# A change to a kernel

A Trainium2 kernel in raw Bass. Each change is traced through the code before it is run; then its result is given, and at the end why.

## The inputs

From the reference program:

~~~python
D_MODEL = 1024
BATCH = 1
SEQ = 256
DEPTH = 2
N_MIXERS = 4
HEAD_DIM = 64
N_HEADS = D_MODEL // HEAD_DIM
ROPE_THETA = 10000.0
RMS_EPS = 1e-6
NEG_INF = -1e30
ATTN_QBLOCK = 128
MOBA_BLOCK = 256
MOBA_TOPK = 3
MOBA_QCHUNK = 32
MLA_HEADS = N_HEADS
MLA_Q_LORA = 3 * D_MODEL // 8
MLA_KV_LORA = D_MODEL // 4
MLA_NOPE = HEAD_DIM
MLA_ROPE = HEAD_DIM // 2
MLA_V = HEAD_DIM
DIL_GROUPS = ((128, 1), (512, 4), (2048, 16))
DIL_HEADS = N_HEADS
DIL_BLOCK = 128
SB_HEADS = N_HEADS
SB_QBLOCK = 128
D_FF = ((8 * D_MODEL // 3 + 255) // 256) * 256
CONV_WIDTH = 3
CHUNK = 64
N_MIXERS_2 = 2
POOL_WINDOWS = (2, 4, 8, 16)
POOL_GROUPS = len(POOL_WINDOWS)
POOL_GW = D_MODEL // POOL_GROUPS
N_HEADS_2 = 16
HEAD_DIM_2 = D_MODEL // N_HEADS_2
LEFT_CHUNKS = 8
BAND_CHUNKS = LEFT_CHUNKS + 1
BAND = BAND_CHUNKS * CHUNK
REL_CLIP = 256
D_FF_2 = 2816
CONV_W = 3
N_A = (DEPTH + 1) // 2
N_B = DEPTH // 2
EPS = 1e-6
_drawn_inputs = setup_inputs
def setup_inputs(seed=0):
    out = dict(first_inputs(seed))
    for name, value in second_inputs(seed + 1).items():
        if name != "x":
            out[name + "_2"] = value
    return out
def setup_inputs(seed=0):
    import zlib
    import numpy as np
    out = dict(_drawn_inputs(seed))
    spreads = {}
    factors = {'norm_mix': 4.531,
     'b_q_norm': 8.0,
     'b_kv_norm': 8.0,
     'ffn_conv_b': 3.134,
     'mix_norm_2': 3.622,
     'ffn_norm_2': 3.356,
     'pool_b_2': 2.757,
     'attn_q_norm_2': 8.0,
     'attn_k_norm_2': 8.0,
     'attn_rel_bias_2': 5.712,
     'ffn_conv_b_2': 4.837}
    for name, (base, spread) in spreads.items():
        noise = np.random.default_rng([zlib.crc32(name.encode()), seed]).standard_normal(out[name].shape)
        drawn = base * np.exp(spread * noise) if base else spread * noise
        out[name] = jnp.asarray(drawn.astype(out[name].dtype))
    for name, factor in factors.items():
        out[name] = (out[name] * factor).astype(out[name].dtype)
    return out
~~~

## The kernel

This version passes the check below. Parts that the changes do not touch are left out, as marked.

~~~python
from contextlib import ExitStack
import numpy as np
import concourse.bass as bass
from concourse import mybir
F32 = mybir.dt.float32
F32R = mybir.dt.float32r
I32 = mybir.dt.int32
ALU = mybir.AluOpType
ACT = mybir.ActivationFunctionType
AX_X = mybir.AxisListType.X
S, D, KD = 256, 1024, 8
NF = 22
# ... lines 13 to 79 left out
def build(nc, dram, out):
    plan, first = unit_plan()
    N_UNITS = len(plan)
    with ExitStack() as ctx:
# ... lines 84 to 110 left out
        s_tp, s_pt, s_av, s_oh, s_ol = sem("s_tp"), sem("s_pt"), sem("s_av"), sem("s_oh"), sem("s_ol")
# ... lines 112 to 125 left out
        xx, xx_on = (x_mem[:, at:at + 2 * KD * S].rearrange("p (k w s) -> p k w s", k=KD, w=2) for at in (0, 56))
# ... lines 127 to 150 left out
        ox = sb("ox", [128, KD, 2, S], F32R, att_mem)
# ... lines 152 to 177 left out
        bank = [two_banks[i // 2][:, i % 2, :] for i in range(4)]
# ... lines 179 to 204 left out
        def unit(n):
            _, _, nk, w = plan[n]
            r = n % RING
            at = place(n)
            return (whi[r][:, at].rearrange("p (k n) -> p k n", k=nk),
                    wlo[r][:, at].rearrange("p (k n) -> p k n", k=nk))
        def place(n):
            _, _, nk, w = plan[n]
            on = 8 if first[DD] <= n < first[DD] + 12 else 0
            return slice(on, on + nk * w)
# ... lines 215 to 238 left out
        HALVES = ((0, slice(0, 128)), (1, slice(128, 384)))
# ... lines 240 to 252 left out
        def n_pair(s, j):
            return 8 * MIX[s] + j + 1
# ... lines 255 to 268 left out
        def av_bank(s, j):
            if s == B:
                return bk(s, 3)
            return bk(s, {A: (1, 3, 3, 2), DD: (3, 1, 3, 2)}[s][j // 2])
        def sync_program(e):
# ... lines 274 to 277 left out
            def load_bias(g):
# ... lines 279 to 281 left out
                elif g >= 2:
                    e.wait_ge(s_msk, n_pair(DD, 2 * (g - 2) + 1))
# ... lines 284 to 287 left out
            def load_quarter(n, q):
                at = slice(512 * q, 512 * q + 512)
                e.dma_start(raw[n][:, at], dram["a_first"][n, q]).then_inc(s_first[n][q], 16)
# ... lines 291 to 323 left out
        def tensor_program(e):
# ... lines 325 to 345 left out
            def across(n, b, k, a, kk, start, stop):
                wh, wl = unit(n)
                po = b[:, :].rearrange("p (m s) -> p m s", m=2)
                for m in range(2):
                    sl = slice(m * 128, (m + 1) * 128)
# ... lines 351 to 353 left out
            def block_wide(n, po, m, k, a, kk, start, stop):
                wh, wl = unit(n)
                sl = slice(m * 128, (m + 1) * 128)
# ... lines 357 to 461 left out
            def scores(s, j, heads):
                if j == 0:
                    e.wait_ge(s_rc, COL[s])
                elif j >= 2:
                    e.wait_ge(s_pt, n_pair(s, j - 2))
# ... lines 467 to 472 left out
            def transposes(s, j):
                e.wait_ge(s_nrm, n_pair(s, j))
                if s == B:
                    e.wait_ge(*((s_pt, n_pair(s, j - 1)) if j else (s_qre, 2)))
# ... lines 477 to 482 left out
            def values(s, j):
                b = av_bank(s, j)[:, 256 * (j % 2):256 * (j % 2) + 256]
                e.wait_ge(s_pt, n_pair(s, j))
                if s == B:
                    if j == 0:
                        e.wait_ge(s_ve, 4)
                    elif j % 2 == 0:
                        e.wait_ge(s_ol, n_pair(s, j - 1))
# ... lines 491 to 498 left out
                for h, q, c in ((0, 0, 0), (0, 1, 1), (1, 1, 2)):
                    for a in range(2):
                        o = slice(64 * a, 64 * a + 64)
                        col = slice((2 * j + a) * 64, (2 * j + a) * 64 + 64)
                        last = e.matmul(b[o, q * 128:(q + 1) * 128], vv[:, h, col], pt[:, a, c * 128:(c + 1) * 128],
                                        start=(h == 0), stop=(c != 1), skip_group_check=True)
                last.then_inc(s_av, 1)
            def project_01(s, u, ks):
                for k in ks:
# ... lines 508 to 510 left out
                    e.wait_ge(s_ol, n_pair(s, k))
                    for c in range(2):
                        last = across(u + c, bk(s, c), k, ox, k, k == 0, k == KD - 1)
                        if k == KD - 1:
                            last.then_inc(s_used, 1)
            def project(s, u, c, ks):
                if ks[0] == 0:
                    weights_here(u + c)
                    if s == B and c == 2:
                        e.wait_ge(s_msk, n_pair(s, 7))
                    else:
                        e.wait_ge(s_pt, n_pair(s, 4 + c))
                for k in ks:
                    last = across_wide(u + c, out_banks(c), k, ox, k, k == 0, k == KD - 1)
                if ks[-1] == KD - 1:
                    last.then_inc(s_used, 1)
            def heads_mixer(s):
# ... lines 528 to 536 left out
                def high(i, h, k):
# ... lines 538 to 546 left out
                    sl = slice(h * 128, (h + 1) * 128)
# ... lines 548 to 550 left out
                def low(i, h, k):
# ... lines 552 to 558 left out
                    sl = slice(h * 128, (h + 1) * 128)
                    return e.matmul(slot_bank(s, i, h)[:, :], x_of(s)[:, k, 0, sl], wl[:, k % 4, :], start=False,
                                    stop=k == KD - 1, skip_group_check=True)
                def high_high(i, h, k, at=slice(0, 512)):
                    wh, _ = unit(u + 2 * i + k // 4)
                    e.matmul(slot_bank(s, i, h)[:, at], x_of(s)[:, k, 0, h * 128:(h + 1) * 128], wh[:, k % 4, at],
                             start=k == 0, stop=False, skip_group_check=True)
                def low_high(i, h, k, at=slice(0, 512)):
                    wh, _ = unit(u + 2 * i + k // 4)
                    e.matmul(slot_bank(s, i, h)[:, at], x_of(s)[:, k, 1, h * 128:(h + 1) * 128], wh[:, k % 4, at],
                             start=False, stop=False, skip_group_check=True)
                def high_low(i, h, k, at=slice(0, 512)):
                    _, wl = unit(u + 2 * i + k // 4)
                    return e.matmul(slot_bank(s, i, h)[:, at], x_of(s)[:, k, 0, h * 128:(h + 1) * 128], wl[:, k % 4, at],
                                    start=False, stop=k == KD - 1, skip_group_check=True)
                LEFT, RIGHT = slice(0, 256), slice(256, 512)
# ... lines 575 to 656 left out
                def quarter(i, h, part):
# ... lines 658 to 660 left out
                    if part == 0:
# ... lines 662 to 667 left out
                        if s == A and i >= 4 and h == 1:
                            e.wait_ge(s_ol, n_pair(s, 2 * i - 7))
# ... lines 670 to 682 left out
                def turn_over(g):
                    e.wait_ge(s_ng, g + 1)
                    for q in range(2):
                        b = turn_bank(s, g, q)
                        if q == 1 and g >= 2:
                            e.wait_ge(s_ol, n_pair(s, 2 * g - 3))
                        for c in range(2):
                            at = q * 256 + c * 128
                            for h in range(2):
                                last = e.transpose(b[:, c * 256 + h * 128:c * 256 + (h + 1) * 128],
                                                   nkq[:, h, at:at + 128], ident)
# ... lines 694 to 700 left out
                def four_scores(g):
                    e.wait_ge(s_nat, n_kh(g, 1))
                    if g:
                        e.wait_ge(s_pt, n_pair(s, 2 * g - 1))
                    q, k = qT[g % 2], kT[g % 2]
                    for c in range(2):
                        for q0, k1 in ((0, 128), (128, 256)):
                            for t in range(4):
                                p = slice(32 * t, 32 * t + 32)
# ... lines 710 to 808 left out
            def latent_mixer():
                s = B
                u = first[B]
                def latent_half(i, h):
# ... lines 813 to 816 left out
                    sl = slice(h * 128, (h + 1) * 128)
# ... lines 818 to 848 left out
                def channels(n, b, col, nk, kk, at, parts=(0, 1)):
                    wh, wl = unit(n)
                    po = b[:, :].rearrange("p (m s) -> p m s", m=2)
                    for m in parts:
                        sl = slice(col + m * 128, col + (m + 1) * 128)
                        for k in range(nk):
                            last = three(po[:, m, :], wh[:, k, sl], wl[:, k, sl], ox[:, kk + k, 0, :],
                                         ox[:, kk + k, 1, :], m == 0 and k == 0, k == nk - 1)
# ... lines 857 to 866 left out
                def value_block(h, c):
                    n = u + 5 + 3 * c
                    wh, wl = unit(n)
                    sl = slice(h * 128, (h + 1) * 128)
# ... lines 871 to 876 left out
                    for k in range(2):
                        last = three(bk(s, 2 + h)[:, :], ox[:, 6 + k, 0, sl], ox[:, 6 + k, 1, sl], wh[:, k, :],
                                     wl[:, k, :], k == 0, k == 1)
                    last.then_inc(s_used if h == 1 else s_vp, 1)
                def query_rope(h):
                    n = u + 6
                    wh, wl = unit(n)
                    sl = slice(h * 128, (h + 1) * 128)
# ... lines 885 to 888 left out
                    for k in range(3):
                        last = three(bk(s, h)[:, :], ox[:, 3 + k, 0, sl], ox[:, 3 + k, 1, sl], wh[:, k, :], wl[:, k, :],
# ... lines 891 to 900 left out
                def turn_query_rope():
                    e.wait_ge(s_rope, 2)
                    for b in range(4):
                        for h in range(2):
                            at = (b % 2) * 256 + h * 128
                            last = e.transpose(TB[:, b // 2, at:at + 128], qrn[:, h, b * 128:(b + 1) * 128], ident)
                        if b % 2:
                            last.then_inc(s_qrt, 1)
                def group_scores(g):
# ... lines 910 to 915 left out
                    for j in (2 * g, 2 * g + 1):
                        if g:
                            e.wait_ge(s_msk, n_pair(s, j - 2))
                        for q0, q1, k1 in blocks:
                            for a in range(2):
                                p = slice(64 * a, 64 * a + 64)
                                e.matmul(score_banks(s, j)[:, a, q0:q0 + k1], qn[p, j, q0:q1], kn[p, j, 0:k1],
                                         start=(q0 == 0), stop=False, skip_group_check=True)
                    for q0, q1, k1 in blocks:
                        for t in range(4):
                            p = slice(32 * t, 32 * t + 32)
# ... lines 927 to 929 left out
                def rows(c, *ks):
                    for k in ks:
                        if k == 0:
                            weights_here(u + 10 + c)
                            e.wait_ge(*((s_qne, 4) if c == 0 else (s_msk, n_pair(s, 7))))
                        e.wait_ge(s_ol, n_pair(s, k))
                        last = across(u + 10 + c, out_bank(s, c), k, ox, k, k == 0, k == KD - 1)
# ... lines 937 to 999 left out
            def pool_mixer():
# ... lines 1001 to 1017 left out
                def linear(g):
# ... lines 1019 to 1021 left out
                    for k in (2 * g, 2 * g + 1):
                        x_here(s, k)
                        for h in range(2):
                            sl = slice(h * 128, (h + 1) * 128)
# ... lines 1026 to 1035 left out
                for g in range(NG):
                    b = bk(s, g)
                    e.wait_ge(s_zz, g + 1)
                    for m in range(2):
                        ch = slice(g * 256 + m * 128, g * 256 + (m + 1) * 128)
# ... lines 1041 to 1053 left out
        def scalar_program(e):
# ... lines 1055 to 1058 left out
            def hi(n):
# ... lines 1060 to 1065 left out
                e.activation(whi[n % RING][:, place(n)], raw[n % RAW][:, 0:nk * w], ACT.Copy).then_inc(s_hi, 1)
            def split_x(s, k):
                e.activation(x_of(s)[:, k, 0, :], xT[:, k, :], ACT.Copy, scale=gain_of(s, k)).then_inc(s_xh, 1)
# ... lines 1069 to 1118 left out
                        split_x(s, 6 + m)
            def high_sums(s):
                e.wait_ge(s_fs, LAYER[s] + 1)
                e.activation(sx[:, 0, :], ssum[:, 0, :], ACT.Copy).then_inc(s_sh, 1)
            def ffn(s, func):
                u = first[s]
                L = LAYER[s]
                cw = lambda tap, f: vcol("conv_w", (L * 3 + tap) * NF + f)
                cb = lambda f: vcol("conv_b", L * NF + f)
                def finish(i):
                    e.wait_ge(s_hb, n_ff(s, i))
                    e.activation(hx[:, 2 * i:2 * i + 2, 0, :], hb[:, :, :], ACT.Copy).then_inc(s_hh, 1)
                for i in range(11):
                    g, ct = gp[i % 2], cts[i % 2]
                    e.wait_ge(s_used, u + 2 * i + 1)
                    e.activation(g[:, :, 2:S + 2], ffn_banks(s, 2 * i)[:, :, 256:512], ACT.Copy).then_inc(s_gl, 1)
                    if i:
                        finish(i - 1)
                    e.wait_ge(s_gr, n_ff(s, i))
                    for m in range(2):
                        e.activation(ct[:, m, :], g[:, m, 0:S], ACT.Identity, scale=cw(0, 2 * i + m),
                                     bias=cb(2 * i + m)).then_inc(s_tap, 1)
                    hi(u + 2 * i + 5)
                    e.wait_ge(s_used, u + 2 * i + 2)
                    e.activation(ubs[i % 2][:, :, :], ffn_banks(s, 2 * i + 1)[:, :, 256:512], ACT.Copy).then_inc(s_ul, 1)
                    e.wait_ge(s_conv, n_ff(s, i))
                    e.activation(ct[:, :, :], ct[:, :, :], func).then_inc(s_act, 1)
                    hi(u + 2 * i + 6)
                finish(10)
                def halves(c):
                    m = 1 if c == 3 else 2
                    e.activation(rtmp[:, 0:m, :], ffn_banks(s, 2 + c)[:, 0:m, 256:512], ACT.Copy).then_inc(s_rl, 1)
                for q in range(9):
                    hi(u + 22 + q + 5)
                    if q % 3 == 2:
                        if s == F3 and q > 2:
                            e.wait_ge(s_res, n_res(s, q // 3 - 1))
                        e.wait_ge(s_used, u + 22 + q + 1)
                        halves(q // 3)
                        if s != F3:
                            next_input(s + 1, q // 3)
                if s == F3:
                    e.wait_ge(s_res, n_res(s, 2))
                e.wait_ge(s_half, L + 1)
                halves(3)
                if s != F3:
                    last_input(s + 1)
                    hi(u + 38)
            def exp_table():
                e.activation(small[:, 0, 8:9], ident[:, 0:1], ACT.Exp)
            def exponentials(s, j):
                sc, low, lsum = scs[j % 4], stat(1, j), stat(2, j)
                e.wait_ge(s_msk, n_pair(s, j))
                for a in range(2):
                    for h, sl in HALVES:
                        last = e.activation(sc[:, a, sl], sc[:, a, sl], ACT.Exp, scale=-1.0,
                                            bias=low[:, 2 * h + a:2 * h + a + 1],
                                            accum_out=lsum[:, 2 * h + a:2 * h + a + 1])
                last.then_inc(s_exp, 1)
            def weights_turned(s, j):
                e.wait_ge(s_tp, n_pair(s, j))
                if j >= 2:
                    e.wait_ge(s_av, n_pair(s, j - 2))
                e.activation(pts[j % 2][:, :, :], turned_banks(s, j)[:, :, 0:384],
                             ACT.Copy).then_inc(s_pt, 1)
            def outputs_hi(s, j):
# ... lines 1185 to 1190 stand in the diff
                    split_x(s + 1, 2 * c)
                    split_x(s + 1, 2 * c + 1)
                hi(u + 5)
                split_pair(0)
                split_pair(1)
                squares(s + 1, 0)
                squares(s + 1, 1)
                hi(u + 6)
                split_pair(2)
                squares(s + 1, 2)
                split_pair(3)
                squares(s + 1, 3)
                high_sums(s + 1)
                hi(u + 7)
                hi(u + 8)
            def heads_mixer(s):
                u = first[s]
                def half_here(i, h):
                    if h == 0:
                        e.wait_ge(s_h0, n_h0(s, i))
                    else:
                        e.wait_ge(s_used, u + 2 * i + 2)
                def natural(g, h):
                    half_here(KQ_SLOT[g], h)
                    e.wait_ge(s_rc, COL[s])
                    if g:
                        e.wait_ge(s_turn, n_turn(s, 2 * g - 1))
                    e.activation(nkq[:, h, :], slot_bank(s, KQ_SLOT[g], h)[:, :], ACT.Copy,
                                 scale=rcol[:, h:h + 1]).then_inc(s_cp, 1)
                    e.wait_ge(s_cp, n_kh(g, h))
                    if g:
                        e.wait_ge(s_hsq, g)
                    e.activation(hsq[:, h, :], nkq[:, h, :], ACT.Square).then_inc(s_ac, 1)
                def value(p, h):
                    half_here(V_SLOT[p], h)
                    e.wait_ge(s_rc, COL[s])
                    e.activation(vv[:, h, p * 512:(p + 1) * 512], slot_bank(s, V_SLOT[p], h)[:, :], ACT.Copy,
                                 scale=rcol[:, h:h + 1]).then_inc(s_vv, 1)
                def turned_over(g):
                    for part, t in ((1, kT), (0, qT)):
                        dst = t[g % 2]
                        e.wait_ge(s_turn, n_turn(s, 2 * g + 1 - part))
                        if g >= 2:
                            e.wait_ge(s_sc, n_pair(s, 2 * (g - 2) + 1))
                        kw = {"scale": (small[:, 10, 0:1] if part == 0 else vcol("k_norm", 0))}
                        e.activation(dst[:, :, :].rearrange("p c s -> p (c s)"),
                                     turn_bank(s, g, 1 - part)[:, :], ACT.Copy, **kw).then_inc(s_te, 1)
                if s == A:
                    hi(u + 5)
                    value(0, 0)
                    value(0, 1)
                    hi(u + 6)
                    hi(u + 7)
                    hi(u + 8)
                    exponentials(s, 0)
                    exponentials(s, 1)
                    hi(u + 9)
                    weights_turned(s, 0)
                    weights_turned(s, 1)
                    hi(u + 10)
                    outputs_hi(s, 0)
                    hi(u + 11)
                    exponentials(s, 2)
                    exponentials(s, 3)
                    hi(u + 12)
                    weights_turned(s, 2)
                    weights_turned(s, 3)
                    outputs_hi(s, 2)
# ... lines 1259 to 1267 left out
                    outputs_hi(s, 4)
# ... lines 1269 to 1273 left out
                    outputs_hi(s, 6)
                    e.wait_ge(s_vec, 16)
                else:
                    e.activation(small[:, 10, 0:1], vcol("q_norm", 0), ACT.Copy, scale=0.125)
# ... lines 1278 to 1298 left out
                    outputs_hi(s, 0)
# ... lines 1300 to 1309 left out
                    outputs_hi(s, 2)
# ... lines 1311 to 1318 left out
                    outputs_hi(s, 4)
# ... lines 1320 to 1324 left out
                    outputs_hi(s, 6)
                mixer_end(s, u + 12)
            def latent_mixer():
# ... lines 1328 to 1345 left out
                def latents_kv():
                    for h in range(2):
                        e.activation(krn[:, h, :], bk(s, h)[:, 256:288], ACT.Copy,
                                     scale=rcol[:, h:h + 1]).then_inc(s_kr, 1)
                    e.wait_ge(s_ly, 1)
                    for h in range(2):
                        e.activation(cc[:, h, 384:640], bk(s, h)[:, 0:256], ACT.Copy,
                                     scale=ly[:, 2 + h:3 + h]).then_inc(s_cc, 1)
                def latents_q():
                    e.wait_ge(s_ly, 2)
                    for h in range(2):
                        e.activation(cc[:, h, 0:384], bk(s, 2 + h)[:, 0:384], ACT.Copy,
                                     scale=ly[:, h:h + 1]).then_inc(s_cc, 1)
                LT = [TB[:, 0, 0:256], TB[:, 1, 0:256], SB[:, 1, 0:256]]
                def latent_hi(t, c):
                    gain = vcol("b_q_norm", c) if c < 3 else vcol("b_kv_norm", c - 3)
                    e.wait_ge(s_lt, t + 1)
                    e.activation(ox[:, 3 + c, 0, :], LT[t % 3], ACT.Copy, scale=gain).then_inc(s_ch, 1)
                def key_rope():
                    e.wait_ge(s_lt, 3)
                    e.activation(krt[:, :], LT[2], ACT.Copy).then_inc(s_krt, 1)
                def keys(b):
                    if b < 3:
                        e.wait_ge(s_kn, b + 1)
                    else:
                        e.wait_ge(s_used, u + 5)
                    e.activation(kn[:, 2 * b:2 * b + 2, :].rearrange("p c s -> p (c s)"), bk(s, b % 2)[:, :],
                                 ACT.Copy).then_inc(s_kne, 1)
                def value_block(h, c):
                    if h == 1:
                        e.wait_ge(s_used, u + 6 + 3 * c)
                    else:
                        e.wait_ge(s_vp, c + 1)
                    e.activation(vv[:, h, c * 512:(c + 1) * 512], bk(s, 2 + h)[:, :],
                                 ACT.Copy).then_inc(s_ve, 1)
                def queries(b):
                    if b % 2:
                        e.wait_ge(s_used, u + 8 + 2 * (b // 2))
                    else:
                        e.wait_ge(s_qn, b // 2 + 1)
                    e.activation(qn[:, 2 * b:2 * b + 2, :].rearrange("p c s -> p (c s)"),
                                 bk(s, (2, 3, 2, 2)[b])[:, :], ACT.Copy).then_inc(s_qne, 1)
                def query_rope(q):
                    e.wait_ge(s_qrt, q + 1)
                    e.activation(qr[:, 2 * q:2 * q + 2, :].rearrange("p c s -> p (c s)"), TB[:, q, :],
                                 ACT.Copy).then_inc(s_qre, 1)
                hi(u + 5)
                exp_table()
                squares_kv(0)
                squares_kv(1)
                hi(u + 6)
                latents_kv()
                latent_hi(0, 3)
                latent_hi(1, 4)
                squares_q(0)
                key_rope()
                squares_q(1)
                keys(0)
                keys(1)
                latents_q()
                keys(2)
                latent_hi(3, 0)
                latent_hi(4, 1)
                latent_hi(5, 2)
                keys(3)
                hi(u + 7)
                hi(u + 8)
                value_block(0, 0)
                value_block(1, 0)
                hi(u + 9)
                queries(0)
                hi(u + 10)
                queries(1)
                query_rope(0)
                query_rope(1)
                hi(u + 11)
                value_block(0, 1)
                exponentials(s, 0)
                queries(2)
                exponentials(s, 1)
                weights_turned(s, 0)
                exponentials(s, 2)
                value_block(1, 1)
                weights_turned(s, 1)
                exponentials(s, 3)
                outputs_hi(s, 0)
                queries(3)
                weights_turned(s, 2)
# ... lines 1434 to 1440 stand in the diff
                exponentials(s, 7)
                outputs_hi(s, 4)
                weights_turned(s, 6)
                hi(u + 12)
                weights_turned(s, 7)
                hi(u + 13)
                outputs_hi(s, 6)
                hi(u + 14)
                mixer_end(s, u + 10)
            def pool_mixer():
                s = POOL
                u = first[s]
                e.wait_ge(s_rc, COL[s])
                for g in range(NG):
                    b = bk(s, g)
                    if g < 3:
                        e.wait_ge(s_pp, g + 1)
                    else:
                        e.wait_ge(s_used, u + 1)
                    for h in range(2):
                        last = e.activation(zz[:, h, g * 256:(g + 1) * 256], b[:, h * 256:(h + 1) * 256], ACT.Copy,
                                            scale=ra[:, 2 + h:3 + h])
                    last.then_inc(s_zz, 1)
                def average(k):
                    g, m = k // 2, k % 2
                    e.wait_ge(s_zw, g + 1)
                    done = e.activation(pu[:, k, :], bk(s, g)[:, m * 256:(m + 1) * 256], ACT.Identity,
                                        scale=vcol("pool_scale", k), bias=bs[:, k:k + 1])
                    if m == 1:
                        done.then_inc(s_uu, 1)
                def averages(g):
                    average(2 * g)
                    average(2 * g + 1)
                def split_pair(g):
                    e.wait_ge(s_res, n_res(s, g))
                    split_x(F2, 2 * g)
                    split_x(F2, 2 * g + 1)
                averages(0)
                average(2)
                split_pair(0)
                average(3)
                squares(F2, 0)
                split_pair(1)
                averages(2)
                squares(F2, 1)
                split_pair(2)
                averages(3)
                squares(F2, 2)
                split_pair(3)
                squares(F2, 3)
                high_sums(F2)
                hi(u + 5)
            def hi_quarter(n, q):
                at = slice(512 * q, 512 * q + 512)
                e.wait_ge(s_first[n][q], 16)
                last = e.activation(whi[n][:, at], raw[n][:, at], ACT.Copy)
                last.then_inc(s_hi if q == 3 else s_hq, 1)
            e.dma_start(raw[0][:, 0:512], dram["a_first"][0, 0]).then_inc(s_first[0][0], 16)
            e.wait_ge(s_ones, 1)
            e.activation(small[:, 0, 8:9], ones[:, 0:1], ACT.Exp)
            for k in range(KD):
                e.wait_ge(s_x[k if k < 2 else k // 2 + 1], 16)
                split_x(A, k)
                hi_quarter(k // 4, k % 4)
                if k == 1:
                    squares(A, 0)
# ... lines 1507 to 1513 left out
            for part in range(2):
                for h in range(2):
                    last = e.activation(sx[:, part, h * 128:(h + 1) * 128], ident, ACT.Copy,
# ... lines 1517 to 1528 left out
        def vector_program(e):
# ... lines 1530 to 1535 left out
            def lo(n):
# ... lines 1537 to 1540 left out
                e.tensor_tensor(wlo[n % RING][:, place(n)], raw[n % RAW][:, 0:nk * w],
                                whi[n % RING][:, place(n)].bitcast(F32), ALU.subtract).then_inc(s_lo, 1)
            def split_x(s, k):
                e.wait_ge(s_xh, n_x(s, k))
                e.scalar_tensor_tensor(out=x_of(s)[:, k, 1, :], in0=xT[:, k, :], scalar=gain_of(s, k),
                                       in1=x_of(s)[:, k, 0, :].bitcast(F32), op0=ALU.mult,
                                       op1=ALU.subtract).then_inc(s_xl, 1)
# ... lines 1548 to 1587 left out
            def low_sums(s):
                e.wait_ge(s_sh, LAYER[s] + 1)
                e.tensor_tensor(sx[:, 1, :], ssum[:, 0, :], sx[:, 0, :].bitcast(F32), ALU.subtract).then_inc(s_hs, 1)
# ... lines 1591 to 1596 left out
            def norm_parts(s, col):
# ... lines 1598 to 1600 left out
                e.tensor_tensor(rr[:, 1, 0:2], col, rr[:, 0, 0:2].bitcast(F32), ALU.subtract).then_inc(s_rr, 1)
# ... lines 1602 to 1663 left out
            def ffn(s):
# ... lines 1665 to 1679 left out
                def low(i):
                    e.wait_ge(s_hh, n_ff(s, i))
                    e.tensor_tensor(hx[:, 2 * i:2 * i + 2, 1, :], hb[:, :, :],
                                    hx[:, 2 * i:2 * i + 2, 0, :].bitcast(F32), ALU.subtract).then_inc(s_hl, 1)
# ... lines 1684 to 1704 left out
                        kept(e.scalar_tensor_tensor(out=ct[:, m, :], in0=g[:, m, 1:S + 1], scalar=cw(1, 2 * i + m),
                                                    in1=ct[:, m, :], op0=ALU.mult, op1=ALU.add))
                    for m in range(2):
                        e.wait_ge(s_dv, own["n"] - 1 + m)
                        last = e.scalar_tensor_tensor(out=ct[:, m, :], in0=g[:, m, 2:S + 2], scalar=cw(2, 2 * i + m),
                                                      in1=ct[:, m, :], op0=ALU.mult, op1=ALU.add)
                    last.then_inc(s_conv, 1)
                    e.wait_ge(s_ul, n_ff(s, i))
                    summed = e.tensor_tensor(ub[:, :, :], ffn_banks(s, 2 * i + 1)[:, :, 0:256], ub[:, :, :], ALU.add)
                    if s == F3:
                        kept(summed)
                        after_own()
                        summed = e.tensor_tensor(ub[:, :, :], ub[:, :, :], rbb, ALU.mult)
                    summed.then_inc(s_ub, 1)
                    lo(n + 5)
                product(10)
                lo(u + 26)
                low(10)
                for q in range(9):
                    lo(u + 22 + q + 5)
                    if q % 3 == 2:
                        residual(s, q // 3, u + 22 + q)
                        if s != F3:
                            next_input(s + 1, q // 3)
                residual_6(s)
                if s != F3:
                    split_x(s + 1, 6)
                    if s + 1 == POOL:
                        fold(ssum, s_add, n_add(POOL, 2))
                        e.wait_ge(s_sq6, 1)
                        e.tensor_tensor(ssum[:, 0, :], ssum[:, 0, :], sq[:, 0, :], ALU.add).then_inc(s_fold, 1)
                        fold(ssum2, s_add2, 2)
                        e.wait_ge(s_sq6, 2)
                        e.tensor_tensor(ssum2[:, 0, :], ssum2[:, 0, :], sq2[:, 0, :], ALU.add).then_inc(s_fold, 1)
                    lo(u + 36)
                residual_7(s)
                if s != F3:
                    split_x(s + 1, 7)
                    if s + 1 != POOL:
                        add_squares(s + 1, 3)
                    if s + 1 in FOLD:
                        e.wait_ge(s_add, n_add(s + 1, 3))
                        e.tensor_tensor(ssum[:, 0, :], ssum[:, 0, :], ssum[:, 1, :], ALU.add).then_inc(s_fold, 1)
                    if s + 1 != POOL:
                        lo(u + 37)
            def shifted(s, j, scale, mask):
                sc, low = scs[j % 4], stat(1, j)
                e.wait_ge(s_sc, n_pair(s, j))
                if j >= 4:
                    e.wait_ge(s_tp, n_pair(s, j - 4))
                for a in range(2):
                    for h, sl in HALVES:
                        last = e.tensor_tensor_reduce(sc[:, a, sl], score_banks(s, j)[:, a, sl], mask[:, a, sl], -scale, 3e38, ALU.add,
                                                      ALU.min, low[:, 2 * h + a:2 * h + a + 1])
                last.then_inc(s_msk, 1)
            def normalize(s, j):
                sc, lsum, linv = scs[j % 4], stat(2, j), stat(3, j)
                e.wait_ge(s_exp, n_pair(s, j))
                kept(e.reciprocal(linv, lsum))
                after_own()
                for a in range(2):
                    for h, sl in HALVES:
                        last = e.tensor_scalar(sc[:, a, sl], sc[:, a, sl], linv[:, 2 * h + a:2 * h + a + 1], None,
                                               ALU.mult)
                last.then_inc(s_nrm, 1)
            def outputs_lo(s, j):
# ... lines 1771 to 1776 stand in the diff
                lo(u + 5)
                split_x(s + 1, 0)
                split_x(s + 1, 1)
                residual(s, 2, u + 2)
                split_x(s + 1, 2)
                split_x(s + 1, 3)
                add_squares(s + 1, 1)
                lo(u + 6)
                split_x(s + 1, 4)
                split_x(s + 1, 5)
                add_squares(s + 1, 2)
                residual(s, 3, u + 3)
                split_x(s + 1, 6)
                split_x(s + 1, 7)
                add_squares(s + 1, 3)
                fold_sums(s + 1)
                low_sums(s + 1)
                lo(u + 7)
            def heads_mixer(s):
                u = first[s]
                def begin():
                    norm_col(s)
                    if s == A:
                        norm_parts(s, rcol)
                        lo(u + 3)
                def row_tables():
                    e.wait_ge(s_row, 1)
                    e.wait_ge(s_sin, 16)
                    by = TB[:, 0, 0:S]
                    e.tensor_tensor(cosr, cst("cos0"), by, ALU.mult)
                    e.tensor_tensor(sinr, sin0[:, :], by, ALU.mult)
                    kept(e.scalar_tensor_tensor(out=minus, in0=sin0[:, :], scalar=-1.0, in1=by, op0=ALU.mult,
                                                op1=ALU.mult))
                    after_own()
                def rotated(g, h):
                    i = KQ_SLOT[g]
                    ps = slot_bank(s, i, h)[:, :].rearrange("p (c s) -> p c s", c=2)
                    dst = (kT, qT)[h][g % 2]
                    if h == 0:
                        e.wait_ge(s_h0, n_h0(s, i))
                    else:
                        e.wait_ge(s_used, u + 2 * i + 2)
                    if g >= 2:
                        e.wait_ge(s_sc, n_pair(s, 2 * (g - 2) + 1))
                    if g or h:
                        e.wait_ge(s_nat, n_kh(g, h) - 1)
                    e.tensor_tensor(rtmp[:, 0, :], ps[:, 1, :], minus, ALU.mult)
                    e.tensor_tensor(rtmp[:, 1, :], ps[:, 0, :], sinr, ALU.mult)
                    e.tensor_tensor(dst[:, :, :], ps, cosrr, ALU.mult).then_inc(s_ev, 1)
                    e.wait_ge(s_ev, n_kh(g, h))
                    e.tensor_tensor(dst[:, :, :], dst[:, :, :], rtmp[:, :, :], ALU.add).then_inc(s_nat, 1)
                def head_scales(g):
                    ss, vs, ys, tt = (small[:, q, :] for q in (7, 8, 9, 11))
                    e.wait_ge(s_ac, 2 * g + 2)
                    e.tensor_reduce(ss, hsq[:, :, :].rearrange("p t (h d) -> p (t h) d", d=64), AX_X,
                                    ALU.add).then_inc(s_hsq, 1)
                    e.wait_ge(s_hsq, g + 1)
                    kept(e.tensor_scalar(vs, ss, 1.0 / 64, EPS, ALU.mult, ALU.add))
                    kept(rsqrt(vs, ys, tt))
                def scaled(g):
                    after_own()
                    ys = small[:, 9, :]
                    n16 = nkq[:, :, :].rearrange("p t (h d) -> p (t h) d", d=64)
                    e.tensor_tensor(n16, n16, ys.unsqueeze(2).to_broadcast([128, 16, 64]), ALU.mult).then_inc(s_ng, 1)
                def normed(g):
# ... lines 1842 to 1853 left out
                if s == A:
# ... lines 1855 to 1870 left out
                    outputs_lo(s, 0)
# ... lines 1872 to 1880 left out
                    outputs_lo(s, 2)
# ... lines 1882 to 1889 left out
                    outputs_lo(s, 4)
# ... lines 1891 to 1895 left out
                    outputs_lo(s, 6)
                    e.wait_ge(s_vec, 16)
                else:
# ... lines 1899 to 1912 left out
                    outputs_lo(s, 0)
# ... lines 1914 to 1921 left out
                    outputs_lo(s, 2)
# ... lines 1923 to 1928 left out
                    outputs_lo(s, 4)
# ... lines 1930 to 1935 left out
                    outputs_lo(s, 6)
                mixer_end(s, u + 12)
            def latent_mixer():
                s = B
                u = first[B]
                def latent_norm(part):
                    at = slice(2 * part, 2 * part + 2)
                    e.wait_ge(s_lsq, 4 - 2 * part)
                    kept(e.tensor_scalar(lv[:, at], tcol[:, at], 1.0 / (256 if part else 384), EPS, ALU.mult, ALU.add))
                    kept(rsqrt(lv[:, at], lt[:, at], rt))
                    after_own()
                    e.tensor_tensor(ly[:, at], lt[:, at], rcol, ALU.mult).then_inc(s_ly, 1)
                LT = [TB[:, 0, 0:256], TB[:, 1, 0:256], SB[:, 1, 0:256]]
                def latent_lo(t, c):
                    gain = vcol("b_q_norm", c) if c < 3 else vcol("b_kv_norm", c - 3)
                    e.wait_ge(s_ch, t + 1 if t < 2 else t)
                    e.scalar_tensor_tensor(out=ox[:, 3 + c, 1, :], in0=LT[t % 3], scalar=gain,
                                           in1=ox[:, 3 + c, 0, :].bitcast(F32), op0=ALU.mult,
                                           op1=ALU.subtract).then_inc(s_cl, 1)
                def key_rope():
                    tmp = rtmp[:, :, 0:32]
                    e.wait_ge(s_kr, 2)
                    e.tensor_tensor(tmp[:, :, 0:16], krn[:, :, 16:32], sin1[:, :, 0:16], ALU.mult)
                    kept(e.tensor_tensor(tmp[:, :, 16:32], krn[:, :, 0:16], sin1[:, :, 16:32], ALU.mult))
                    after_own()
                    kept(e.tensor_tensor(krn[:, :, :], krn[:, :, :], cos1, ALU.mult))
                    after_own()
                    for h in range(2):
                        last = e.tensor_tensor(kr4[:, h, :, :], krn[:, h, :].unsqueeze(1).to_broadcast([128, 4, 32]),
                                               tmp[:, h, :].unsqueeze(1).to_broadcast([128, 4, 32]), ALU.add)
                    last.then_inc(s_krr, 1)
                def query_rope(h):
                    ps = bk(s, h)[:, :].rearrange("p (h d) -> p h d", d=32)
                    tm = scs[h][:, :, :].rearrange("p a k -> p (a k)")[:, 0:512]
                    tm3 = tm.rearrange("p (h d) -> p h d", d=32)
                    q3 = qrn[:, h, :].rearrange("p (h d) -> p h d", d=32)
                    wide = lambda x, at, n: x[:, h, at:at + n].unsqueeze(1).to_broadcast([128, 16, n])
                    if h == 0:
                        e.wait_ge(s_qr, 1)
                    else:
                        e.wait_ge(s_used, u + 7)
                    e.tensor_tensor(tm3[:, :, 0:16], ps[:, :, 16:32], wide(sin1, 0, 16), ALU.mult)
                    e.tensor_tensor(tm3[:, :, 16:32], ps[:, :, 0:16], wide(sin1, 16, 16), ALU.mult)
                    kept(e.tensor_tensor(q3, ps, wide(cos1, 0, 32), ALU.mult))
                    after_own()
                    e.tensor_tensor(qrn[:, h, :], qrn[:, h, :], tm, ALU.add).then_inc(s_rope, 1)
                def pair(j):
                    shifted(s, j, 96 ** -0.5, mask0)
                norm_col(s)
                lo(u + 4)
                latent_norm(1)
                key_rope()
                latent_lo(0, 3)
                latent_lo(1, 4)
                lo(u + 5)
                latent_norm(0)
                lo(u + 6)
                latent_lo(3, 0)
                latent_lo(4, 1)
                latent_lo(5, 2)
                lo(u + 7)
                lo(u + 8)
                query_rope(0)
                query_rope(1)
                lo(u + 9)
                lo(u + 10)
                pair(0)
                pair(1)
                normalize(s, 0)
                pair(2)
                normalize(s, 1)
                pair(3)
                normalize(s, 2)
                lo(u + 11)
                normalize(s, 3)
                outputs_lo(s, 0)
                pair(4)
# ... lines 2013 to 2020 stand in the diff
                outputs_lo(s, 4)
                lo(u + 12)
                lo(u + 13)
                outputs_lo(s, 6)
                lo(u + 14)
                mixer_end(s, u + 10)
            def pool_gains():
                v = lambda name: vec[:, VEC_AT[name]:VEC_AT[name] + 8]
                e.tensor_tensor(gg, v("norm_final"), v("mix_norm_2"), ALU.mult)
                e.tensor_tensor(bs, v("pool_b"), v("pool_scale"), ALU.mult)
                e.memset(gain2[:, :, 0:1], 1.0)
                last2 = vec[:, VEC_AT["norm_final"] + 6:VEC_AT["norm_final"] + 8].unsqueeze(2)
                e.tensor_tensor(gain2[:, :, 1:2], last2, last2, ALU.mult).then_inc(s_gg, 1)
                e.wait_ge(s_gg, 1)
            def pool_mixer():
                s = POOL
                u = first[s]
                e.wait_ge(s_sum, s + 1)
                sums = SB[:, 0, 0:4].rearrange("p (h w) -> p h w", h=2)
                e.tensor_scalar(va[:, 0:2], sums[:, :, 0], 1.0 / D, EPS, ALU.mult, ALU.add)
                kept(e.tensor_scalar(va[:, 2:4], sums[:, :, 1], 1.0 / D, None, ALU.mult))
                after_own()
                kept(e.scalar_tensor_tensor(out=va[:, 2:4], in0=va[:, 0:2], scalar=EPS, in1=va[:, 2:4], op0=ALU.mult,
                                            op1=ALU.add))
                rsqrt(va, ra, ta).then_inc(s_rc, 1)
                norm_parts(s, ra[:, 0:2])
                norm_diag(s)
                norm_row(s, 0)
                e.wait_ge(s_rb, ROW[s])
                e.wait_ge(s_xh, n_x(s, KD - 1))
                def normed(*chunks):
                    for k in chunks:
                        kept(e.scalar_tensor_tensor(out=xT[:, k, :], in0=xT[:, k, :], scalar=vcol("norm_final", k),
                                                    in1=rb[:, :], op0=ALU.mult, op1=ALU.mult))
                def averages(g):
                    xp = xT[:, 2 * g:2 * g + 2, :]
                    e.wait_ge(s_uu, g + 1)
                    after_own()
                    e.tensor_tensor(xp, xp, pu[:, 2 * g:2 * g + 2, :], ALU.add).then_inc(s_res, 1)
                normed(0, 1, 2)
                averages(0)
                normed(3)
                split_x(F2, 0)
                split_x(F2, 1)
                averages(1)
                normed(4, 5)
                split_x(F2, 2)
                split_x(F2, 3)
                normed(6, 7)
                averages(2)
                add_squares(F2, 1)
                split_x(F2, 4)
                split_x(F2, 5)
                averages(3)
                add_squares(F2, 2)
                split_x(F2, 6)
                split_x(F2, 7)
                lo(u + 3)
                add_squares(F2, 3)
                fold_sums(F2)
                low_sums(F2)
                lo(u + 4)
            e.memset(ones[:, :], 1.0).then_inc(s_ones, 1)
            e.memset(ones_r[:, :].bitcast(F32), 1.0).then_inc(s_ones_r, 1)
            def lo_quarter(n, q):
                at = slice(512 * q, 512 * q + 512)
# ... lines 2087 to 2090 left out
                e.tensor_tensor(wlo[n][:, at], raw[n][:, at], whi[n][:, at].bitcast(F32),
                                ALU.subtract).then_inc(s_lo if q == 3 else s_lq, 1)
# ... lines 2093 to 2155 left out
    return tuple(np.tile(f(ang).astype(np.float32), (4, 1)) for f in (np.cos, np.sin))
# ... lines 2157 to 2173 left out
    both = []
# ... lines 2175 to 2177 left out
    return np.ascontiguousarray(np.stack(both, 1), dtype=np.float32)
# ... lines 2179 to 2233 left out
~~~

## The check

Each version is built for the chip and then run in the instruction-level simulator with its race detector on. The run must end, and the outputs must be finite and agree with the reference within bounds. A version can fail by a data race, a semaphore race, a deadlock, NaN or inf, wrong values, a read of memory that it has not written, or a refusal by the build. The simulator fills memory that was never written with NaN and refuses most reads of bytes that still belong to an earlier tile. The race detector takes semaphore waits and drains, with what follows from them, as order. Queue order serves between TensorE's matmuls and transposes, except in the row-tile case below; on another engine it does not order a compute instruction's write after an earlier compute instruction's read, whatever the distance. It also counts as data races, when nothing orders them, two engines on one PSUM bank and 32-partition quadrant, reads included; two matmuls from different row tiles of one tiling mode into one bank and quadrant; and two Pool instructions in which different Q7 cores both read or both write the same 16 partitions, the cores being counted from each operand's start partition. A wait on an engine's compute instruction covers its earlier compute instructions. Most reads of SBUF or PSUM bytes last written under another tensor's name are refused, padding included.

## Change 1, to the kernel above

~~~diff
--- before.py
+++ after.py
@@ -1185,6 +1185,10 @@
                 e.wait_ge(s_av, n_pair(s, j + 1))
                 e.activation(ox[:, j:j + 2, 0, :], av_bank(s, j).rearrange("p (c s) -> p c s", c=2),
                              ACT.Copy).then_inc(s_oh, 2)
+            def output_hi(s, j):
+                at = slice(256 * (j % 2), 256 * (j % 2) + 256)
+                e.wait_ge(s_av, n_pair(s, j))
+                e.activation(ox[:, j, 0, :], av_bank(s, j)[:, at], ACT.Copy).then_inc(s_oh, 1)
             def mixer_end(s, u):
                 def split_pair(c):
                     e.wait_ge(s_res, n_res(s, c))
@@ -1434,7 +1438,8 @@
                 exponentials(s, 4)
                 weights_turned(s, 3)
                 exponentials(s, 5)
-                outputs_hi(s, 2)
+                output_hi(s, 2)
+                output_hi(s, 3)
                 weights_turned(s, 4)
                 exponentials(s, 6)
                 weights_turned(s, 5)
@@ -1771,6 +1776,11 @@
                 e.wait_ge(s_oh, n_pair(s, j + 1))
                 e.tensor_tensor(ox[:, j:j + 2, 1, :], av_bank(s, j).rearrange("p (c s) -> p c s", c=2),
                                 ox[:, j:j + 2, 0, :].bitcast(F32), ALU.subtract).then_inc(s_ol, 2)
+            def output_lo(s, j):
+                at = slice(256 * (j % 2), 256 * (j % 2) + 256)
+                e.wait_ge(s_oh, n_pair(s, j))
+                e.tensor_tensor(ox[:, j, 1, :], av_bank(s, j)[:, at], ox[:, j, 0, :].bitcast(F32),
+                                ALU.subtract).then_inc(s_ol, 1)
             def mixer_end(s, u):
                 residual(s, 0, u)
                 residual(s, 1, u + 1)
@@ -2013,8 +2023,9 @@
                 pair(5)
                 normalize(s, 4)
                 pair(6)
+                output_lo(s, 2)
                 normalize(s, 5)
-                outputs_lo(s, 2)
+                output_lo(s, 3)
                 pair(7)
                 normalize(s, 6)
                 normalize(s, 7)
~~~

### Trace

1. The diff, hunk by hunk.
- Hunk 1 adds ScalarE `output_hi(s, j)`: waits `s_av >= n_pair(s, j)`, copies 256 columns of PSUM `av_bank(s, j)` into `ox[:, j, 0, :]`, adds 1 to `s_oh`.
- Hunk 2 replaces `outputs_hi(s, 2)` in ScalarE's `latent_mixer` (s = B) with `output_hi(s, 2)`, `output_hi(s, 3)` at the same place.
- Hunk 3 adds VectorE `output_lo(s, j)`: waits `s_oh >= n_pair(s, j)`, reads the same PSUM columns and `ox[:, j, 0, :]`, writes `ox[:, j, 1, :]`, adds 1 to `s_ol`.
- Hunk 4 replaces `outputs_lo(s, 2)` in VectorE's `latent_mixer` with `output_lo(s, 2)` before `normalize(s, 5)` and `output_lo(s, 3)` after it.

2. Numbers. `n_pair(s, j) = 8 * MIX[s] + j + 1`. With m = 8·MIX[B], pair 2 has count m+3 and pair 3 has m+4. For s == B, `av_bank` returns `bk(s, 3)` whatever j is. In `values`, `b = av_bank(s, j)[:, 256 * (j % 2):256 * (j % 2) + 256]`, so pair 2 writes columns 0:256 and pair 3 columns 256:512. At 4 bytes each, 512 columns are 2048 bytes, one bank. The matmuls write `b[o, ...]` with `o` = 0:64 and 64:128, so all four quadrants. Both pairs share one bank on every quadrant.

3. Slices and operands. `at` is 0:256 for j = 2 and 256:512 for j = 3, the same columns that the `(c s)` rearrange with c = 2 gave to c = 0 and c = 1. `ox[:, j, 0, :]` is [128, 256], matching the PSUM slice. ScalarE and VectorE may read PSUM; `output_lo` has one PSUM tensor input and one SBUF input, both starting at partition 0. `ox[:, j, 0, :]` is written under the name `ox` by `output_hi(s, j)`, and the wait on `s_oh >= n_pair(s, j)` puts that write before its read. Shapes, values and legality hold.

4. Semaphore totals. `s_oh` stands at m+2 after `outputs_hi(s, 0)`, goes to m+3, m+4 by the two new copies, then m+6 and m+8 as before. `s_ol` does likewise: m+2, m+3, m+4, m+6, m+8. Each semaphore keeps a single incrementing engine. The new waits are `s_av >= m+3`, `m+4` and `s_oh >= m+3`, `m+4`; `values` adds 1 to `s_av` per pair, so each threshold names one instruction. Waiters on `s_ol` in `rows`: k = 2 waits m+3, now met by `output_lo(s, 2)`, which itself waited for `output_hi(s, 2)`; k = 3 waits m+4. Both halves of `ox[:, k]` are in place when `across` reads them. No wait has become ambiguous.

5. The order before the change. `outputs_hi(s, 2)` waited `s_av >= n_pair(s, 3)` = m+4, so both `values(s, 2)` and `values(s, 3)` had completed before ScalarE read the bank. `outputs_lo(s, 2)` waited `s_oh >= m+4`, after the whole ScalarE read. `values(s, 4)` waits `s_ol >= n_pair(s, 3)`. The bank was held by one engine at a time: TensorE, ScalarE, VectorE, TensorE.

6. Is `output_hi(s, 2)` ordered against `values(s, 3)`? The ScalarE queue now reads `weights_turned(s, 3)`, `exponentials(s, 5)`, `output_hi(s, 2)`. The waits met on the way: `weights_turned(s, 3)` waits `s_tp >= m+4` and `s_av >= n_pair(s, 1)` = m+2, then raises `s_pt` to m+4. `values(s, 3)` waits `s_pt >= m+4`, so it starts only after that copy; j = 3 is odd, so the printed `elif j % 2 == 0` wait on `s_ol` is skipped. `exponentials(s, 5)` waits `s_msk >= m+6`, raised by VectorE `pair(5)`. `shifted(s, 5)` waits `s_sc >= m+6` and `s_tp >= n_pair(s, 1)`. Could `s_sc >= m+6` imply that `values(s, 3)` is done? That needs `values(s, 3)` ahead of the scores of pair 5 on TensorE. The TensorE call order is in lines left out. `output_hi(s, 2)` waits only `s_av >= m+3`, which covers `values(s, 2)` and earlier TensorE work. `exponentials(s, 4)` precedes `weights_turned(s, 3)` on ScalarE and needs the scores of pair 4; `group_scores` issues pairs 4 and 5 together, with the rope matmuls of both after them. The printed lines thus point to those scores lying before `values(s, 3)`, which would leave this read unordered with the matmuls into columns 256:512. Lines 491 to 498 of `values` are also left out, so this pair is likely but not proven.

7. Is `output_lo(s, 2)` ordered against `output_hi(s, 3)`? This pair is fully printed. `output_lo(s, 2)` waits `s_oh >= m+3`, which covers `output_hi(s, 2)` and earlier ScalarE instructions, not the next one. Its VectorE neighbours before it: `normalize(s, 4)` waits `s_exp >= m+5` (`exponentials(s, 4)`, earlier on ScalarE); `pair(6)` waits `s_sc >= m+7` and `s_tp >= n_pair(s, 2)`. For `s_sc >= m+7` to follow `output_hi(s, 3)`, TensorE would have had to wait on that copy's own increment or on one that follows it, such as `s_pt >= m+5` in `values(s, 4)`. But `values(s, 4)` also waits `s_ol >= m+4`, which VectorE raises after `pair(6)`; were it ahead of those scores, the passing version would have hung. The printed waits in `group_scores` are on `s_msk` only. In the other direction, `output_hi(s, 3)` waits only `s_av >= m+4`, raised by `values(s, 3)`, which has no printed wait on `s_ol`; the ScalarE waits before it reach VectorE only as far as `pair(5)`, which precedes `output_lo(s, 2)`. So VectorE reads columns 0:256 and ScalarE reads columns 256:512 of `bk(s, 3)` on all quadrants with nothing between them. The Trainium skill, page "PSUM — Partial Sum Buffer", states that two engines on one bank and quadrant collide, a ScalarE read with a VectorE read included, and at disjoint columns too. The check counts this as a data race.

8. A third pair: `output_lo(s, 2)` against `values(s, 3)`. Its wait chain ends at `s_av >= m+3`, so the matmuls of pair 3 are covered only if the unseen TensorE order puts them before the scores of pair 6. Left open.

9. Deadlock? `output_lo(s, 2)` now sits ahead of `normalize(s, 5)` and needs `output_hi(s, 2)`, which needs `values(s, 2)` and, by queue, `pair(5)`; none of these needs `normalize(s, 5)` by a printed wait, since `transposes(s, 3)` waits for `normalize(s, 3)`, not for a later `normalize`. `output_lo(s, 3)` waits m+4 where `outputs_lo(s, 2)` did. No cycle appears.

10. Later reuse. `values(s, 4)` waits `s_ol >= m+4`, raised by `output_lo(s, 3)`, which covers `output_lo(s, 2)` and, through `s_oh >= m+4`, both ScalarE copies. That edge stays closed.

11. Weighing. Values, counts and operands are sound and the run should not hang. The bank is no longer handed over whole. The first conflict met would be `output_hi(s, 2)` against the matmuls of `values(s, 3)`, likely on the printed lines; the firmer one is `output_lo(s, 2)` against `output_hi(s, 3)`, unordered in both directions whatever the schedule. Either is a PSUM bank conflict on `bk(B, 3)`. The forecast is a data race.

Verdict before the run: it fails with a data race (chance of passing: 4 in 100).

### Result

The version failed with a data race.

~~~text
PsumBankConflict: PSUM bank conflict (core 0): Activation READ(banks1) and the earlier PE WRITE(banks1) both use PSUM bank 3, partitions 0-31, and nothing orders them: the earlier instruction is PE instruction #2290 and engine Activation is only synchronized with PE instructions through #2285.
Prior Instruction I-7251 :  PE Matmult out=[dt.float32@banks1_set+896:[[1024, 64], [1, 128]]] in=[dt.float32@pt1_set+256:[[768, 128], [1, 128]], dt.float32@vv_set+1408:[[2048, 128], [1, 64]]] start_tensor_calc=False stop_tensor_calc=True tile_size=(128, 64) tile_position=(0, 0) 
Current Instruction I-1049 : ACT Activation wait:S[s_av]>=11 out=[dt.float32r@ox_set+1024:[[4096, 128], [1, 256]]] in=[dt.float32@banks1_set+512:[[1024, 128], [1, 256]], 0, 1, 0] func=ActivationFunctionType.Copy  update:S[s_oh]++1
~~~

## Trying a fix

Step 6 found it. The wait `s_av >= 11` is m+3 with m = 8, so `output_hi(s, 2)` covers PE only through #2285. Matmul #2290 (`banks1` +896, `vv` +1408) is the last a = 0 one of `values(s, 3)`. Step 7's reads need the same cure: whole-bank waits.

~~~diff
--- before.py
+++ after.py
@@ -1188,5 +1188,5 @@
             def output_hi(s, j):
                 at = slice(256 * (j % 2), 256 * (j % 2) + 256)
-                e.wait_ge(s_av, n_pair(s, j))
+                e.wait_ge(s_av, n_pair(s, j | 1))
                 e.activation(ox[:, j, 0, :], av_bank(s, j)[:, at], ACT.Copy).then_inc(s_oh, 1)
             def mixer_end(s, u):
@@ -1779,5 +1779,5 @@
             def output_lo(s, j):
                 at = slice(256 * (j % 2), 256 * (j % 2) + 256)
-                e.wait_ge(s_oh, n_pair(s, j))
+                e.wait_ge(s_oh, n_pair(s, j | 1))
                 e.tensor_tensor(ox[:, j, 1, :], av_bank(s, j)[:, at], ox[:, j, 0, :].bitcast(F32),
                                 ALU.subtract).then_inc(s_ol, 1)
~~~

For j = 2 and 3, `j | 1` is 3, so both copies follow `values(s, 3)` and both subtractions follow both copies; counts are unchanged. The new risk is a deadlock, as `output_lo(s, 2)` precedes `normalize(s, 5)`. In the passing version `transposes(s, 5)` needed `weights_turned(s, 4)`, queued behind `outputs_hi(s, 2)`, so `values(s, 3)` cannot depend on it. Left-out users of `s_ol` at m+3 remain a small risk. Chance of passing: 91 in 100.

The patched version passed the check.

The passing run confirms that the two whole-bank waits close the reported conflict and do not deadlock; it was not run on a chip. The patch cures the fault. Neither wait was tested alone, so the need for the `s_oh` wait is not proven by a run. Given up is the early copy of pair 2 before `values(s, 3)`; the split copies, the separate counts and `output_lo(s, 2)` ahead of `normalize(s, 5)` stay.

## Why change 1 failed

The deciding rule is in the Trainium skill, page "PSUM — Partial Sum Buffer": two engines on one bank and quadrant collide even at disjoint columns. Before the change, `outputs_hi(s, 2)` and `outputs_lo(s, 2)` handed the bank over whole, by `n_pair(s, j + 1)`.

On a chip, if they overlap, that raises `PSUM_COLLISION` and the reader mostly gets wrong data (not run).

The trace in hindsight. Step 6 decided it: it named `output_hi(s, 2)` against `values(s, 3)`, and rested on the left-out TensorE call order and left-out lines of `values`; the message settles that doubt. One claim is false: step 7 calls its pair fully printed, though lines 910 to 915 of `group_scores`, lines 491 to 498 of `values` and the TensorE call order are left out, so step 11's "whatever the schedule" is not proven either. Step 7's second fault, `output_lo(s, 2)` against `output_hi(s, 3)`, was never reported; in the patched version `output_lo` waits for both copies, which orders that pair. Step 8 rested on unseen order and stays open for the failing version; the same waits close it in the patched version, since both copies follow `values(s, 3)`.

To carry over. When a PSUM evacuation is split so that part of a bank is read earlier, check that every matmul and every other engine's access in the same bank and quadrant is still ordered either before that read or after it. Disjoint columns do not make the early read safe.
